# A change to a kernel

A Trainium2 kernel in raw Bass. Each change is traced through the code before it is run; then its result is given, and at the end why.

## The inputs

From the reference program:

~~~python
D_MODEL = 2048
BATCH = 1
SEQ = 256
DEPTH = 2
D_MIX = D_MODEL
RET_HEADS = 4
RET_DIM = D_MIX // 4
RET_HEAD_DIM = RET_DIM // RET_HEADS
RET_CHUNK = 128
ROPE_BASE = 10000.0
HG_HEADS = 4
HG_DIM = D_MIX // 4
HG_HEAD_DIM = HG_DIM // HG_HEADS
HG_CHUNK = 64
M_DIM = D_MIX - RET_DIM - HG_DIM
M_HEAD_DIM = 64
M_HEADS = M_DIM // M_HEAD_DIM
M_GROUPS = 2
M_STATE = 128
M_CONV = 4
M_CHUNK = 128
M_CONV_DIM = M_DIM + 2 * M_GROUPS * M_STATE
D_FF = 4 * D_MODEL
DEEPNORM_ALPHA = (2 * DEPTH) ** 0.25
DEEPNORM_BETA = (8 * DEPTH) ** -0.25
LN_EPS = 1e-5
RMS_EPS = 1e-6
N_ADA = 6
IN_SPLITS = (RET_DIM, RET_DIM, RET_DIM, RET_DIM,
             HG_DIM, HG_DIM, HG_DIM, HG_DIM,
             M_DIM, M_CONV_DIM, M_HEADS)
IN_COLS = 4 * RET_DIM + 4 * HG_DIM + M_DIM + M_CONV_DIM + M_HEADS
kernel_name = "hymba_style_ret_hgrn2_ssd_deepnorm_adaln"
_drawn_inputs = setup_inputs
def setup_inputs(seed: int = 0) -> dict:
    key = jax.random.key(seed)
    ks = jax.random.split(key, 20)
    f32 = jnp.float32
    nrm = lambda k, shp, s: jax.random.normal(k, shp, f32) * s
    dt0 = jnp.exp(jax.random.uniform(ks[12], (DEPTH, M_HEADS), f32, math.log(1e-3), math.log(1e-1)))
    return {
        "x": nrm(ks[0], (BATCH, SEQ, D_MODEL), 1.0),
        "c": nrm(ks[1], (BATCH, D_MODEL), 1.0),
        "positions": jnp.tile(jnp.arange(SEQ, dtype=jnp.int32)[None], (BATCH, 1)),
        "lb_logits": nrm(ks[2], (DEPTH, HG_DIM), 0.1),
        "w_in": nrm(ks[3], (DEPTH, D_MODEL, IN_COLS), D_MODEL ** -0.5),
        "w_out": nrm(ks[4], (DEPTH, D_MIX, D_MODEL), D_MIX ** -0.5 * DEEPNORM_BETA),
        "w_ada": nrm(ks[5], (DEPTH, D_MODEL, N_ADA * D_MODEL), 0.3 * D_MODEL ** -0.5),
        "b_ada": nrm(ks[6], (DEPTH, N_ADA * D_MODEL), 0.02),
        "ln_g": 1.0 + nrm(ks[7], (DEPTH, 2, D_MODEL), 0.02),
        "ln_b": nrm(ks[8], (DEPTH, 2, D_MODEL), 0.02),
        "hg_norm_w": 1.0 + nrm(ks[9], (DEPTH, HG_DIM), 0.02),
        "m_conv_w": nrm(ks[10], (DEPTH, M_CONV, M_CONV_DIM), M_CONV ** -0.5),
        "m_conv_b": nrm(ks[11], (DEPTH, M_CONV_DIM), 0.02),
        "m_dt_bias": dt0 + jnp.log(-jnp.expm1(-dt0)),
        "m_a_log": jnp.log(jax.random.uniform(ks[13], (DEPTH, M_HEADS), f32, 1.0, 16.0)),
        "m_d": 1.0 + nrm(ks[14], (DEPTH, M_HEADS), 0.02),
        "m_norm_w": 1.0 + nrm(ks[15], (DEPTH, M_DIM), 0.02),
        "w1": nrm(ks[16], (DEPTH, D_MODEL, D_FF), D_MODEL ** -0.5),
        "w2": nrm(ks[17], (DEPTH, D_FF, D_MODEL), D_FF ** -0.5 * DEEPNORM_BETA),
    }
def setup_inputs(seed=0):
    import zlib
    import numpy as np
    out = dict(_drawn_inputs(seed))
    spreads = {}
    factors = {'lb_logits': 5.962, 'hg_norm_w': 8.0, 'm_conv_b': 5.687, 'm_d': 8.0, 'm_norm_w': 7.327}
    for name, (base, spread) in spreads.items():
        noise = np.random.default_rng([zlib.crc32(name.encode()), seed]).standard_normal(out[name].shape)
        drawn = base * np.exp(spread * noise) if base else spread * noise
        out[name] = __import__('jax').numpy.asarray(drawn.astype(out[name].dtype))
    for name, factor in factors.items():
        out[name] = (out[name] * factor).astype(out[name].dtype)
    return out
~~~

## The kernel

This version passes the check below. Parts that the changes do not touch are left out, as marked.

~~~python
import math
from contextlib import ExitStack
import numpy as np
import concourse.bass as bass
from concourse import mybir
ALU = mybir.AluOpType
ACT = mybir.ActivationFunctionType
AX = mybir.AxisListType
F32 = mybir.dt.float32
F32R = mybir.dt.float32r
BF16 = mybir.dt.bfloat16
I32 = mybir.dt.int32
ds = bass.ds
P = 128
D = 2048
SEQ = 256
DEPTH = 2
KT = D // P
DFF = 4 * D
# ... lines 20 to 26 stand in the diff
NUNIT = NPASS * KT
FF0 = 9
TAIL, LAST_TAIL = 4, 6
H_AT = {0: 0, 1: 1, 2: 2, 4: 3, 6: 4, 8: 5, 10: 6, 12: 7}
# ... lines 31 to 33 left out
ALPHA = (2 * DEPTH) ** 0.25
# ... lines 35 to 50 stand in the diff
C1 = 6.28125
# ... lines 52 to 54 left out
K_ID, K_TRI, K_DG = 0, 128, 128 + 384
K_KEEP = K_DG + 1024
K_ML = K_KEEP
K_LM, K_FREQ = K_ML + 9 * 128, K_ML + 9 * 128 + 1024
K_ALL = K_FREQ + 64
T_C, T_HGW, T_CB, T_MNW, T_CW, T_LB, T_LNG, T_LNB = 192, 208, 216, 240, 256, 352, 360, 408
def constants():
# ... lines 62 to 78 left out
    for h in range(4):
        lg = float(np.float32(math.log(1.0 - 2.0 ** (-5 - h))))
        k[:, K_DG + h * SEQ:K_DG + (h + 1) * SEQ] = np.where(i >= t, np.exp(lg * np.maximum(i - t, 0)), 0.0) * P ** -0.5
    expo = np.linspace(0.0, 1.0, 64, dtype=np.float32)
# ... lines 83 to 89 stand in the diff
            size = int(np.prod(shape[1:])) * (2 if dt == BF16 else 4)
            if at is None:
                at = place["at"]
                place["at"] += (size + 31) // 32 * 32
            t = nc.alloc_sbuf_tensor_at(name, shape, dt, offset=at)
            return t
# ... lines 96 to 101 stand in the diff
        T2h = sb("T2h", [P, KT, SEQ], F32R)
# ... lines 103 to 105 left out
        RAW = sb("RAW", [P, RAW_SLOTS, UW])
# ... lines 107 to 109 left out
        ACC = sb("ACC", [P, UW])
        K = sb("K", [P, K_KEEP])
        MLR = sb("MLR", [P, 9 * P], F32R)
        LM = sb("LM", [P, 8 * P], BF16)
        COS = sb("COS", [P, 2, 64])
        SIN = sb("SIN", [P, 2, 64])
        PT = sb("PT", [P, 456])
        ADA = sb("ADA", [P, DEPTH * 96])
        CT = sb("CT", [P, KT])
# ... lines 119 to 123 left out
        SC = sb("SC", [P, 2, KT])
        SH = sb("SH", [P, 2, KT])
# ... lines 126 to 142 left out
        SSQ = sb("SSQ", [P, 8])
        DTC = sb("DTC", [P, 2, 2, 16])
# ... lines 145 to 152 left out
        def W(name, kb, shape, dt=F32):
            return sb(name, shape, dt, at=w_at + kb * KB)
# ... lines 155 to 193 left out
        TX = W("TX", 0, [P, 4, SEQ])
# ... lines 195 to 198 left out
        GB = W("GB", 16, [P, D])
# ... lines 200 to 207 stand in the diff
        FREQ = W("FREQ", 12, [P, 64])
        POSI = sb("POSI", [P, 2], I32, at=w_at + 13 * KB)
        POSF = W("POSF", 14, [P, 2])
        ANG = W("ANG", 16, [P, 2, 64])
        RND = W("RND", 17, [P, 2, 64])
        S2 = W("S2", 18, [P, 2, 64])
        E16 = W("E16", 19, [P, KT])
        LX = W("LX", 20, [P, 8])
        LMX = W("LMX", 21, [P, 4])
        AL = W("AL", 22, [16, DEPTH])
        PS = ctx.enter_context(nc.psum_tensor("PS", [P, 8, 512], F32))
        PB = [PS[:, i, :] for i in range(8)]
        class Signal:
            def __init__(self, name, per=0, first=0):
                self.sem = ctx.enter_context(nc.semaphore(name))
# ... lines 223 to 250 stand in the diff
        rs_in = Signal("rs_in", 5)
# ... lines 252 to 261 left out
        hg_lo = Signal("hg_lo", 1)
# ... lines 263 to 321 left out
        pro_in = Signal("pro_in")
        pro_x = Signal("pro_x")
        pro_T = Signal("pro_T")
        pro_pt = Signal("pro_pt")
        pro_act = Signal("pro_act")
        pro_c = Signal("pro_c")
        pro_cT = Signal("pro_cT")
        pro_k = Signal("pro_k")
        pro_lm = Signal("pro_lm")
        pro_dve = Signal("pro_dve")
# ... lines 332 to 340 left out
        w_in_r = w_in.rearrange("l k n -> (l k) n")
        w_out_r = w_out.rearrange("l k n -> (l k) n")
        w_ada_r = w_ada.rearrange("l k n -> (l k) n")
# ... lines 344 to 350 left out
        ones = K[:, K_TRI + P:K_TRI + P + 1]
# ... lines 352 to 366 left out
        def work(p, b):
            return PB[4 * (1 - p % 2) + b]
        def split_unit(g, m):
            return m < 2 * KT and (g > 0 or m >= KT)
        def ff_pass(g, m):
            if split_unit(g, m):
                return 10 + m // 8
# ... lines 374 to 383 stand in the diff
            return (a - 64) % ADR_SLOTS
# ... lines 385 to 395 stand in the diff
            before = sum(u <= n for u in BY_POOL[layer])
            if by_pool(layer, n):
                return lo_pool.sem, lo_pool.at(layer, before)
            return lo_done.sem, lo_done.at(layer, n + 1 - before)
# ... lines 400 to 406 stand in the diff
            return width(n // KT) if n < FF0 * KT else UW
# ... lines 408 to 411 left out
        def _(sp):
            def ada_load(a):
                q, k = divmod(a, 16)
                if a >= 64 + ADR_SLOTS:
                    sp.wait_ge(ada_mac.sem, ada_added(a - ADR_SLOTS))
                row, col = ADA_SEQ[q] // 12 * D + k * P, ADA_SEQ[q] % 12 * UW
                sp.dma_start(ADR[:, adr_slot(a), :], w_ada_r[row:row + P, col:col + UW]
# ... lines 419 to 443 stand in the diff
                            src = w_out_r[ds(layer * D + OUT_ORDER[kt] * P, P), (p - 7) * UW:(p - 6) * UW]
# ... lines 445 to 461 left out
            for i in range(8):
                r, ch = divmod(i, 4)
                sp.wait_ge(x_out.sem, i + 1)
                cols = slice(ch * 512, (ch + 1) * 512)
                sp.dma_start(out_r[:, r, cols], X[:, r, cols]).then_inc(out_done.sem, 16)
            sp.wait_ge(out_done.sem, 16 * 8)
        @block.gpsimd
        def _(pool):
            link = Order(pool, order["pool"])
            pool.memset(EPS[:, :], LN_EPS)
# ... lines 472 to 485 stand in the diff
                    pool.wait_ge(gated.sem, gated.at(layer, k + b + 1))
                    xc = X[:, r, col:col + 512]
                    pool.tensor_tensor(xc, xc, Y4[:, b, :], ALU.add).then_inc(x_add.sem, 1)
# ... lines 489 to 546 left out
        def _(act):
# ... lines 548 to 565 left out
            for dst, src in ((CS[:, :], c.rearrange("b (t p) -> (b t) p", p=P)), (K[:, 0:P], consts[:, 0:P])):
# ... lines 567 to 572 stand in the diff
                act.dma_start(dst, src, allow_slow_non_contiguous=True).then_inc(pro_in.sem, 16)
            act.wait_ge(pro_T.sem, 1)
# ... lines 575 to 585 stand in the diff
                act.wait_ge(unit_done.sem, unit_done.at(layer, n + 1) - W_SLOTS)
                act.activation(WH[:, wh_slot(layer, n), 0:w], RAW[:, k, 0:w], ACT.Copy).then_inc(hi_done.sem, 1)
            def t_out(tt_, src, k, dst, hi_sig, scale, bias):
                for j in range(2):
# ... lines 590 to 593 left out
                    act.activation(dst[:, j, :], cols, ACT.Identity, bias=b, scale=s).then_inc(hi_sig.sem, 1)
            def h_tiles(layer, s, b):
                if b == 0:
                    act.wait_ge(cols_set.sem, cols_set.at(layer, s + 1))
                if b == 0:
                    act.wait_ge(xT_first.sem, xT_first.at(layer, s + 1))
                for j in range(2):
                    if b or j:
                        act.wait_ge(xT.sem, xT.at(layer, 8 * s + b + 1))
                    kt = 2 * b + j
                    cols = x_bank(layer, s, kt)[:, j * SEQ:(j + 1) * SEQ]
                    bias, scale = SH[:, s, kt:kt + 1], SC[:, s, kt:kt + 1]
# ... lines 606 to 611 stand in the diff
                act.wait_ge(t2_T.sem, t2_T.at(layer, which))
# ... lines 613 to 633 left out
            def layer_norm(layer, s, n):
# ... lines 635 to 641 left out
                if 2 * layer + s + 1 < 2 * DEPTH:
# ... lines 643 to 649 stand in the diff
# ... lines 650 to 673 left out
            def conv_tap3(layer, p, src, dst, first, count):
                act.wait_ge(set_free.sem, set_free.at(layer, p + 1))
                for j in range(count):
                    t = first + j
                    act.activation(dst[:, j, :], src[:, j, :], ACT.Identity, bias=cCB[:, t:t + 1],
                                   scale=cCW[:, 3, t:t + 1]).then_inc(cv_in.sem, 1)
            def hg_out(layer, i, p):
# ... lines 681 to 683 left out
# ... lines 684 to 717 stand in the diff
# ... lines 718 to 842 left out
        def _(dve):
            link = Order(dve, order["dve"])
            tt, ts, stt = dve.tensor_tensor, dve.tensor_scalar, dve.scalar_tensor_tensor
            def ada_mul(a):
                q, k = divmod(a, 16)
# ... lines 848 to 854 stand in the diff
                    ins = stt(ACC[:, :], w, CT[:, k:k + 1], ACC[:, :], ALU.mult, ALU.add)
                ins.then_inc(ada_mac.sem, 1)
            def ada_out(sum_count, col, bank_ap):
                dve.wait_ge(ada_sum.sem, sum_count)
# ... lines 859 to 865 stand in the diff
                    ins = stt(gb, work(p, 2 + h)[:, :], 1.0, gb, ALU.add, ALU.add)
                ins.then_inc(ada_cols.sem, 1)
            def conditioning_out(q, p, b):
# ... lines 869 to 882 stand in the diff
                dve.tensor_copy(cMNW[:, :], PT[:, ds(layer * 8 + T_MNW, 8)])
                dve.tensor_copy(cCW[:, :, :], PT[:, ds(layer * 48 + T_CW, 48)])
                dve.tensor_copy(cLB[:, :], LBT[:, ds(layer * 4, 4)])
                dve.tensor_copy(cOML[:, :], OML[:, ds(layer * 4, 4)])
                dve.tensor_copy(cMD[:, :], MD[:, ds(layer * 16, 16)])
                dve.tensor_copy(cDTB[:, :], DTB[:, ds(layer, 1)])
                dve.tensor_copy(cNA[:, :], NA[:, ds(layer, 1)])
            def tables():
# ... lines 891 to 904 left out
                ts(ANG[:, :, :], ANG[:, :, :], 3.1415925, -3.1415925, ALU.min, ALU.max).then_inc(pro_dve.sem, 1)
            def tables_end():
                dve.wait_ge(pro_act.sem, 5)
                ts(NA[:, :], AL[:, :], -1.0, None, ALU.mult)
                link(tt(LMX[:, :], LX[:, 0:4], LX[:, 4:8], ALU.add))
                link(dve.reciprocal(LMX[:, :], LMX[:, :]))
                dve.memset(LBT[:, 0:4], 0.0)
                link(tt(LBT[:, 4:8], LX[:, 4:8], LMX[:, :], ALU.mult))
# ... lines 913 to 944 stand in the diff
                tt(WL[:, k, 0:w], RAW[:, k, 0:w], WH[:, wh_slot(layer, n), 0:w].bitcast(F32),
                   ALU.subtract).then_inc(lo_done.sem, 1)
# ... lines 947 to 949 left out
            def h_lo(layer, s, b):
                for kt in (2 * b, 2 * b + 1):
                    t_lo(TX, hT_tx, hT_tx.at(layer, 16 * s + kt + 1), kt, HTh[:, kt, :], HTl[:, kt, :], hT_ready)
# ... lines 953 to 1094 left out
            def sub_layer_cols(layer, s):
                a0, li = layer * 96 + 48 * s, 2 * layer + s - 1
                dve.wait_ge(ada_cols.sem, cols_at(layer, 3 + 6 * s))
                sc, sh, shift = SC[:, s, :], SH[:, s, :], ADA[:, ds(a0, 16)]
                if li < 0:
                    ts(sc, ADA[:, ds(a0 + 16, 16)], 1.0, None, ALU.add)
                    dve.tensor_copy(sh, shift).then_inc(cols_set.sem, 1)
                else:
                    link(ts(sc, ADA[:, ds(a0 + 16, 16)], 1.0, None, ALU.add))
                    link(tt(sh, sc, PT[:, T_LNB + 16 * li:T_LNB + 16 * li + 16], ALU.mult))
                    tt(sh, sh, shift, ALU.add)
                    tt(sc, sc, PT[:, T_LNG + 16 * li:T_LNG + 16 * li + 16], ALU.mult).then_inc(cols_set.sem, 1)
# ... lines 1107 to 1116 left out
            def hg_mask(layer, i, p):
# ... lines 1118 to 1124 left out
                    dve.wait_ge(hg_o.sem, hg_o.at(layer, i))
# ... lines 1126 to 1144 stand in the diff
                            lo_split(layer, n + AHEAD)
# ... lines 1146 to 1149 left out
                        if at == (8, 11):
                            sub_layer_cols(layer, 1)
# ... lines 1152 to 1161 stand in the diff
                                ts(fh, fh, cOML[:, h:h + 1], cLB[:, h:h + 1], ALU.mult, ALU.add
# ... lines 1163 to 1169 stand in the diff
                            ins.then_inc(hg_lo.sem, 1)
# ... lines 1171 to 1348 left out
        def _(pe):
            mm, tr = pe.matmul, pe.transpose
            def ada_sums(mac_count, bank_ap):
                pe.wait_ge(ada_mac.sem, mac_count)
                for i in range(8):
                    ins = mm(bank_ap[:, i:i + 1], ACC[:, i * P:(i + 1) * P], ones, start=True, stop=True)
                ins.then_inc(ada_sum.sem, 1)
            def gate_sums(mac_count, p):
                pe.wait_ge(ada_mac.sem, mac_count)
                for h in range(2):
                    ins = mm(work(p, 2 + h)[:, :], ones_all, ACC[:, h * 512:(h + 1) * 512], start=True, stop=True)
# ... lines 1360 to 1373 stand in the diff
            for j, rows in enumerate((P, P, 104, 96)):
# ... lines 1375 to 1377 left out
            def x_transpose(layer, s, b):
                if b >= 4:
                    pe.wait_ge(hT_tx.sem, hT_tx.at(layer, 16 * s + 2 * (b - 4) + 2))
                if b == 3 and (layer or s):
                    pe.wait_ge(hT_tx.sem, hT_tx.at(layer, 16 * s + 2))
                pe.wait_ge(x_ready.sem, x_ready.at(layer, 6 * s + (2 if b == 0 else 4 if b < 4 else 6)) - 6)
                for j in range(2):
                    for r in range(2):
                        kt = 2 * b + j
                        ins = tr(x_bank(layer, s, kt)[:, j * SEQ + r * P:j * SEQ + (r + 1) * P],
                                 X[:, r, kt * P:(kt + 1) * P], ident)
# ... lines 1389 to 1411 stand in the diff
                for i, (a, w) in enumerate(((HTh, WH), (HTh, WL), (HTl, WH))):
                    if i == 0:
                        pe.wait_ge(hT_hi.sem, hT_hi.at(layer, 16 * s + kt + 1))
                    if i == 2:
                        pe.wait_ge(hT_ready.sem, hT_ready.at(layer, 16 * s + kt + 1))
                    for j in range(8):
                        dst = bank(p, j // 2)[:, (j % 2) * SEQ:(j % 2 + 1) * SEQ]
                        ins = mm(dst, w[:, slot[w is WL], j * P:(j + 1) * P], a[:, kt, :],
                                 start=first and i == 0 and j % 2 == 0, stop=last and i == 2, skip_group_check=True)
                ins.then_inc(unit_done.sem, 1)
# ... lines 1422 to 1513 left out
            def rows_to_t2(src, bank_of, n):
                for j in range(n):
                    for r in range(2):
# ... lines 1517 to 1526 stand in the diff
                    if p == 3:
                        pe.wait_ge(hg_ms.sem, hg_ms.at(layer, 4))
                        pe.wait_ge(hg_sx.sem, hg_sx.at(layer, 2))
                    if p == 4:
# ... lines 1531 to 1540 left out
                        pe.wait_ge(t2_hi.sem, t2_hi.at(layer, 16))
# ... lines 1542 to 1552 stand in the diff
                                    ins = tr(work(1, t)[:, h * P:(h + 1) * P], E[:, 2 * h + t, :], ident)
                            ins.then_inc(hg_logT.sem, 1)
                        if p in (2, 3) and kt in HG_X:
                            i = (p - 2) * 4 + HG_X.index(kt)
                            if i == 0:
                                pe.wait_ge(hg_lo.sem, hg_lo.at(layer, 1))
# ... lines 1559 to 1686 left out
                for g in range(GROUPS):
                    for m in range(4 * KT):
# ... lines 1689 to 1720 left out
                        if n in ADA_DUE[layer]:
# ... lines 1722 to 1727 left out
                            else:
# ... lines 1729 to 1735 stand in the diff
                mm(work(15, ch)[:, :], ident, LNB[:, ch * 512:(ch + 1) * 512], start=True, stop=False)
# ... lines 1737 to 1742 left out
def kernel(**inputs):
# ... lines 1744 to 1747 left out
    arrays, args = {}, []
    for name in _INS + ["consts"]:
# ... lines 1750 to 1755 stand in the diff
    return r.results[0]["out_0"]
~~~

## The check

Each version is built for the chip and then run in the instruction-level simulator with its race detector on. The run must end, and the outputs must be finite and agree with the reference within bounds. A version can fail by a data race, a semaphore race, a deadlock, NaN or inf, wrong values, a read of memory that it has not written, or a refusal by the build. The simulator fills memory that was never written with NaN and refuses most reads of bytes that still belong to an earlier tile.

## Change 1, to the kernel above

~~~diff
--- before.py
+++ after.py
@@ -20,7 +20,16 @@
 IN_COLS = 6672
 UW = 1024
 RAW_SLOTS, W_SLOTS, ADR_SLOTS = 9, 6, 3
-PRO_SLOTS = 16
+PRO_SLOTS = 4
+FIRST = [[(1, 1), (0, 0), (0, 1), (1, 0)] if 1 <= b <= 4 else [(0, 0), (0, 1), (1, 0), (1, 1)] for b in range(8)]
+FIRST_TILES = [(b, 2 * b + j, which) for b in range(8) for j, which in FIRST[b]]
+BY_TENSOR = [4 * b for b in range(1, 5)]
+BY_VECTOR = [i for i in range(32) if i not in BY_TENSOR]
+FIRST_UNITS = [[(0, 2 * b), (0, 2 * b + 1)] + ([(1, 2 * b - 8), (1, 2 * b - 7)] if b >= 4 else []) for b in range(8)]
+FIRST_ORDER = [u for units in FIRST_UNITS for u in units]
+EARLY = len(FIRST_ORDER)
+PASS0_END = FIRST_ORDER.index((0, 15)) + 1
+PRE = {1: 8, 3: 9, 4: 10, 8: 12, 9: 13, 11: 14, 15: 15}
 AHEAD = 4
 ADA_LAG = 5
 NPASS = 25
@@ -35,16 +44,17 @@
 LN_EPS, RMS_EPS = 1e-5, 1e-6
 ADA_SEQ = [0, 1, 2, 3, 6, 7, 8, 9, 4, 5, 10, 11, 12, 13, 14, 15, 18, 19, 20, 21, 16, 17, 22, 23]
 ADA_POS = {q: s for s, q in enumerate(ADA_SEQ)}
-ADA_PLAN = [[(6, 0, 18), (7, 19, 34), (8, 35, 50), (9, 75, 92), (4, 93, 106), (5, 107, 134),
+ADA_PLAN = [[(6, 24, 35), (7, 36, 50), (8, 51, 92), (9, 93, 106), (4, 107, 125), (5, 126, 140),
              (10, 144, 172), (11, 173, 195), (12, 196, 220), (13, 221, 248), (14, 249, 266),
              (15, 267, 292), (18, 293, 315), (19, 316, 340), (20, 341, 364), (21, 365, 392)],
             [(16, 80, 106), (17, 107, 134), (22, 144, 172), (23, 173, 195)]]
+SPARSE = [51, 54, 57, 60, 63, 67, 71, 75, 78, 80, 82, 84, 85, 87, 89, 91]
 ADA_AT = [{}, {}]
 ADA_DUE = [{due: q for q, _, due in plan} for plan in ADA_PLAN]
 for plan, at_ in zip(ADA_PLAN, ADA_AT):
     for q_, n0, due in plan:
         for k_ in range(16):
-            at_.setdefault(n0 + k_ * (due - n0) // 16, []).append(16 * ADA_POS[q_] + k_)
+            at_.setdefault(SPARSE[k_] if q_ == 8 else n0 + k_ * (due - n0) // 16, []).append(16 * ADA_POS[q_] + k_)
 COL0 = [2048, 3072, 5120, 6144, 0, 1024, 4096]
 OUT_ORDER = [4, 5, 6, 7, 0, 1, 2, 3] + list(range(8, 16))
 TWO_PI = 2 * math.pi
@@ -83,7 +93,7 @@
     k[:, K_FREQ:K_FREQ + 64] = np.float32(1.0) / (np.float32(10000.0) ** expo)
     return k
 def hybrid_trunk(nc, x, c, positions, lb_logits, w_in, w_out, w_ada, b_ada, ln_g, ln_b, hg_norm_w,
-                 m_conv_w, m_conv_b, m_dt_bias, m_a_log, m_d, m_norm_w, w1, w2, consts, out):
+                 m_conv_w, m_conv_b, m_dt_bias, m_a_log, m_d, m_norm_w, w1, w2, consts, ada_first, x_turned, out):
     with ExitStack() as ctx:
         place = {"at": (nc.sbuf_base + 63) // 64 * 64}
         def sb(name, shape, dt=F32, at=None):
@@ -96,6 +106,7 @@
         base = place["at"]
         X = sb("X", [P, 2, D])
         DIAG = sb("DIAG", [P, P], at=place["at"])
+        XT = sb("XT", [P, KT, 2, SEQ], at=place["at"])
         HT = sb("HT", [P, KT, 2, SEQ], F32R)
         HTh, HTl = HT[:, :, 0, :], HT[:, :, 1, :]
         t2h_at = place["at"]
@@ -200,8 +211,8 @@
         LNB = W("LNB", 24, [P, D])
         Y4 = W("Y4", 0, [P, 4, 512])
         FS, SQ = Y4[:, 0:2, :], Y4[:, 2:4, :]
-        PACC = [[ACC, W("ACC2", 24, [P, UW])], [W("ACC3", 28, [P, UW]), W("ACC4", 4, [P, UW])]]
-        RAW2 = sb("RAW2", [P, PRO_SLOTS - RAW_SLOTS, UW], at=t2h_at)
+        FT = sb("FT", [P, PRO_SLOTS, D], at=t2h_at)
+        CROW = W("CROW", 24, [P, D])
         ST = W("ST", 0, [P, 4, P])
         CS = W("CS", 3, [KT, P])
         LMs = W("LMs", 8, [P, 1024])
@@ -223,28 +234,35 @@
                 self.per, self.first = per, first
             def at(self, layer, count):
                 return self.first + layer * self.per + count
-        raw_in = [Signal(f"raw_in{i}", 0, 16 * 64 // PRO_SLOTS) for i in range(RAW_SLOTS)]
-        raw2_in = [Signal(f"raw2_in{i}") for i in range(PRO_SLOTS - RAW_SLOTS)]
+        raw_in = [Signal(f"raw_in{i}") for i in range(RAW_SLOTS)]
+        pro_tile = [Signal(f"pro_tile{i}") for i in range(PRO_SLOTS)]
+        pro_crow = Signal("pro_crow")
+        pro_silu = Signal("pro_silu")
+        pro_xt = Signal("pro_xt")
+        pro_ct = Signal("pro_ct")
+        pro_dot = Signal("pro_dot")
+        pro_pe = Signal("pro_pe")
+        pro_cols = Signal("pro_cols")
         hi_done = Signal("hi_done", NUNIT)
         lo_done = Signal("lo_done", NUNIT - len(BY_POOL[0]))
         lo_pool = Signal("lo_pool", len(BY_POOL[0]))
         unit_done = Signal("unit_done", NUNIT, W_SLOTS)
         set_free = Signal("set_free", 7)
         ada_in = [Signal(f"ada_in{i}") for i in range(ADR_SLOTS)]
-        ada_mac = Signal("ada_mac", 192, 64 + 2)
-        ada_sum = Signal("ada_sum", 12, 4)
-        ada_cols = Signal("ada_cols", 12, 4)
+        ada_mac = Signal("ada_mac")
+        ada_sum = Signal("ada_sum")
+        ada_cols = Signal("ada_cols")
         ada_total = Signal("ada_total")
         tail = Signal("tail", 6)
         x_ready = Signal("x_ready", 12, 6)
         x_res = Signal("x_res", 2)
         x_out = Signal("x_out")
-        xT = Signal("xT", 16)
-        xT_first = Signal("xT_first", 2)
+        xT = Signal("xT", 16, -8)
+        xT_first = Signal("xT_first", 2, -1)
         hT_hi = Signal("hT_hi", 32)
         hT_tx = Signal("hT_tx", 32)
         hT_ready = Signal("hT_ready", 32)
-        cols_set = Signal("cols_set", 2)
+        cols_set = Signal("cols_set", 2, -1)
         t2_T = Signal("t2_T", 3)
         t2_hi = Signal("t2_hi", 16)
         t2_ready = Signal("t2_ready", 16)
@@ -374,10 +392,16 @@
             return FF0 if m < KT else 12 + m // KT
         def ff_sums(layer, g, a):
             return ff_sum.at(layer, 8 * g - 4 + 2 * (a + 1))
+        def pre(layer, kt):
+            return (1, kt if layer else PRE[kt])
         def is_gate(q):
             return q % 12 // 2 in (2, 5)
+        def summed(q):
+            return ADA_POS[q] + 1 - 4
+        def blocks_of(q):
+            return 16 * summed(q)
         def cols_at(layer, q):
-            return ADA_POS[12 * layer + q] + 1
+            return summed(12 * layer + q)
         def x_bank(layer, s, kt):
             return work(s * FF0, 3 if kt == 1 and (layer or s) else kt // 2 % 4)
         def adr_slot(a):
@@ -385,11 +409,11 @@
         def ada_arrived(a):
             return ada_in[adr_slot(a)].sem, 16 * ((a - 64) // ADR_SLOTS + 1)
         def ada_added(a):
-            return a + 1 + 2
-        def pro_slot(a):
-            i = a % PRO_SLOTS
-            return (RAW[:, i, :], raw_in[i].sem) if i < RAW_SLOTS else (RAW2[:, i - RAW_SLOTS, :],
-                                                                        raw2_in[i - RAW_SLOTS].sem)
+            return a + 1 - 64
+        def tile_used(i):
+            if i in BY_TENSOR:
+                return pro_pe.sem, BY_TENSOR.index(i) + 1
+            return pro_dot.sem, BY_VECTOR.index(i) + 1
         def by_pool(layer, n):
             return n in BY_POOL[layer]
         def lo_ready(layer, n):
@@ -400,7 +424,7 @@
         def raw_slot(layer, n):
             return (layer * NUNIT + n) % RAW_SLOTS
         def raw_landed(layer, n):
-            return raw_in[0].first + 16 * ((layer * NUNIT + n) // RAW_SLOTS + 1)
+            return 16 * ((layer * NUNIT + n) // RAW_SLOTS + 1)
         def wh_slot(layer, n):
             return (layer * NUNIT + n) % W_SLOTS
         def unit_width(n):
@@ -419,25 +443,33 @@
                              ).then_inc(ada_in[adr_slot(a)].sem, 16)
             def raw_load(layer, n, src):
                 slot = raw_slot(layer, n)
-                if layer == 0 and n < RAW_SLOTS:
-                    sp.wait_ge(ada_mac.sem, 2 + 64 - PRO_SLOTS + n + 1)
-                else:
+                if layer or n >= RAW_SLOTS:
                     sp.wait_ge(unit_done.sem, unit_done.at(layer, n + 1) - RAW_SLOTS)
                 if len(src.shape) == 3:
                     dst = RAW[:, slot, :].rearrange("p (t n) -> p t n", t=2)
                 else:
                     dst = RAW[:, slot, 0:src.shape[1]]
                 sp.dma_start(dst, src).then_inc(raw_in[slot].sem, 16)
-            for a in range(64):
-                if a >= PRO_SLOTS:
-                    sp.wait_ge(ada_mac.sem, a - PRO_SLOTS + 3)
-                dst, arrived = pro_slot(a)
-                sp.dma_start(dst, w_ada_r[(a % 16) * P:(a % 16 + 1) * P, (a // 16) * UW:(a // 16 + 1) * UW]
-                             ).then_inc(arrived, 16)
+            sp.dma_start(CROW[:, :], c.squeeze(0).partition_broadcast(P)).then_inc(pro_crow.sem, 16)
+            n = 0
+            for b in range(8):
+                for i in range(4 * b, 4 * b + 4):
+                    if i >= PRO_SLOTS:
+                        sp.wait_ge(*tile_used(i - PRO_SLOTS))
+                    sp.dma_start(FT[:, i % PRO_SLOTS, :], ada_first[i]).then_inc(pro_tile[i % PRO_SLOTS].sem, 16)
+                    if i % 8 == 0:
+                        t0 = i // 2
+                        sp.dma_start(XT[:, t0:t0 + 4, 1, :], x_turned[t0 * P:(t0 + 4) * P, :].rearrange(
+                            "(t p) n -> p t n", p=P)).then_inc(pro_xt.sem, 16)
+                for p, kt in FIRST_UNITS[b]:
+                    raw_load(0, n, w_in_r[kt * P:(kt + 1) * P, COL0[p]:COL0[p] + UW])
+                    n += 1
             for layer in range(DEPTH):
                 for p in range(FF0):
                     for kt in range(KT):
                         n = p * KT + kt
+                        if layer == 0 and n < EARLY:
+                            continue
                         if p < 7:
                             src = w_in_r[ds(layer * D + kt * P, P), COL0[p]:COL0[p] + width(p)]
                         else:
@@ -472,14 +504,15 @@
             pool.memset(RV[:, :], 1.0)
             pool.memset(RR[:, :], 1.0).then_inc(unit_done.sem, W_SLOTS)
             pool.memset(IDLE[:, :], 0.0)
-            pool.memset(SSQ[:, :], 1.0).then_inc(ada_mac.sem, 2)
+            pool.memset(SSQ[:, :], 1.0)
+            pool.wait_ge(pro_dot.sem, 14)
+            for dst, src in ((LMs[:, :], consts[:, K_LM:K_LM + 1024]), (MLR[:, :], consts[:, K_ML:K_LM]),
+                             (K[:, K_DG:], consts[:, K_DG:K_KEEP])):
+                pool.dma_start(dst, src).then_inc(pro_k.sem, 16)
+            pool.wait_ge(pro_dot.sem, len(BY_VECTOR))
             pool.dma_start(X[:, :, :], x_r).then_inc(pro_x.sem, 16)
             pool.wait_ge(pro_x.sem, 16)
             pool.memset(NMR[:, :], 0.0).then_inc(x_ready.sem, 6)
-            pool.wait_ge(ada_mac.sem, 64 + 2)
-            for dst, src in ((LMs[:, :], consts[:, K_LM:K_LM + 1024]), (MLR[:, :], consts[:, K_ML:K_LM]),
-                             (K[:, K_DG:], consts[:, K_DG:K_KEEP])):
-                pool.dma_start(dst, src).then_inc(pro_k.sem, 16)
             def add_y(layer, k, half):
                 for b in range(4):
                     r, col = b // 2, half * UW + (b % 2) * 512
@@ -567,6 +600,8 @@
                 act.dma_start(dst, src).then_inc(pro_c.sem, 16)
             for dst, src in first:
                 act.dma_start(dst, src).then_inc(pro_st.sem, 16)
+            act.wait_ge(pro_crow.sem, 16)
+            act.activation(CROW[:, :], CROW[:, :], ACT.Silu).then_inc(pro_silu.sem, 1)
             act.wait_ge(pro_cT.sem, 1)
             act.activation(E16[:, :], PB[0][:, 0:KT], ACT.Exp, scale=-1.0).then_inc(pro_act.sem, 1)
             for dst, src in loads:
@@ -575,11 +610,6 @@
             act.activation(PT[:, :], PB[1][:, 0:456], ACT.Copy).then_inc(pro_pt.sem, 1)
             act.wait_ge(pro_in.sem, 16 * 6)
             act.activation(AL[:, :], AL[:, :], ACT.Exp).then_inc(pro_act.sem, 1)
-            act.wait_ge(pro_dve.sem, 1)
-            act.activation(LX[:, :], LX[:, :], ACT.Exp).then_inc(pro_act.sem, 1)
-            act.wait_ge(pro_dve.sem, 2)
-            act.activation(SIN[:, :, :], ANG[:, :, :], ACT.Sin).then_inc(pro_act.sem, 1)
-            act.activation(S2[:, :, :], ANG[:, :, :], ACT.Sin, scale=0.5).then_inc(pro_act.sem, 1)
             def hi_split(layer, n):
                 w, k = unit_width(n), raw_slot(layer, n)
                 act.wait_ge(raw_in[k].sem, raw_landed(layer, n))
@@ -606,6 +636,16 @@
                     act.activation(HTh[:, kt, :], cols, ACT.Identity, bias=bias, scale=scale).then_inc(hT_hi.sem, 1)
                     if kt >= 4:
                         act.wait_ge(hT_ready.sem, hT_ready.at(layer, 16 * s + kt - 3))
+                    act.activation(TX[:, kt % 4, :], cols, ACT.Identity, bias=bias, scale=scale
+                                   ).then_inc(hT_tx.sem, 1)
+            def first_tiles(b):
+                act.wait_ge(pro_cols.sem, b + 1)
+                act.wait_ge(pro_xt.sem, 16 * (b // 2 + 1))
+                for kt in (2 * b, 2 * b + 1):
+                    cols, bias, scale = XT[:, kt, 1, :], SH[:, 0, kt:kt + 1], SC[:, 0, kt:kt + 1]
+                    act.activation(HTh[:, kt, :], cols, ACT.Identity, bias=bias, scale=scale).then_inc(hT_hi.sem, 1)
+                    if kt >= 4:
+                        act.wait_ge(hT_ready.sem, hT_ready.at(0, kt - 3))
                     act.activation(TX[:, kt % 4, :], cols, ACT.Identity, bias=bias, scale=scale
                                    ).then_inc(hT_tx.sem, 1)
             def t2_chunk(layer, which, p, banks, kt0, count0, weights=None):
@@ -643,7 +683,7 @@
                     h_tiles(layer + s, 1 - s, 0)
                 next_split(layer, n + 1)
             def evacuate(layer, p):
-                act.wait_ge(unit_done.sem, unit_done.at(layer, KT * (p + 1)))
+                act.wait_ge(unit_done.sem, unit_done.at(layer, KT * (p + 1) if layer or p else PASS0_END))
                 halves = [(r, h) for r in range(2) for h in range(2)]
                 if p == 0:
                     act.activation(QT[:, 0:2, :], bank(0, 0)[:, :], ACT.Copy)
@@ -684,34 +724,47 @@
                 act.activation(LF[:, t, h * P:(h + 1) * P], o, ACT.Copy)
                 act.activation(HJ[:, :], o, ACT.Square, accum_out=SSQ[:, t * 4 + h:t * 4 + h + 1]
                                ).then_inc(hg_oe.sem, 1)
+            act.wait_ge(pro_pt.sem, 1)
             act.activation(ACT_IDLE[:, :], PT[:, 0:1], ACT.Identity)
-            for n in range(2):
-                hi_split(0, n)
-            h_tiles(0, 0, 0)
-            for n in range(2, W_SLOTS):
+            n = 0
+            for b in range(8):
+                first_tiles(b)
+                for _ in FIRST_UNITS[b]:
+                    hi_split(0, n)
+                    n += 1
+                if b == 1:
+                    act.wait_ge(pro_dve.sem, 1)
+                    act.activation(LX[:, :], LX[:, :], ACT.Exp).then_inc(pro_act.sem, 1)
+                    act.wait_ge(pro_dve.sem, 2)
+                    act.activation(SIN[:, :, :], ANG[:, :, :], ACT.Sin).then_inc(pro_act.sem, 1)
+                    act.activation(S2[:, :, :], ANG[:, :, :], ACT.Sin, scale=0.5).then_inc(pro_act.sem, 1)
+            for n in range(EARLY, EARLY + AHEAD):
                 hi_split(0, n)
             for layer in range(DEPTH):
                 for p in range(FF0):
                     for kt in range(KT):
                         n = p * KT + kt
+                        if layer == 0 and n < EARLY:
+                            continue
                         if W_SLOTS <= n + AHEAD < FF0 * KT + 2:
                             hi_split(layer, n + AHEAD)
                         at = (p, kt)
                         if p == 0 and kt % 2 == 0 and kt < 14:
                             h_tiles(layer, 0, kt // 2 + 1)
-                        if at == (1, 3) and layer == 0:
+                        if at == (1, 15) and layer == 0:
+                            act.wait_ge(pro_x.sem, 16)
                             for r in range(2):
                                 act.activation(X[:, r, :], X[:, r, :], ACT.Copy, scale=ALPHA)
                         if at == (8, 6):
                             scale_ln(layer, 0)
-                        if at == (1, 1) and layer == 0:
+                        if at == pre(layer, 1) and layer == 0:
                             act.wait_ge(pro_lm.sem, 1)
-                        if kt == 1 and 1 <= p <= 7:
+                        if at == pre(layer, 1) or kt == 1 and 2 <= p <= 7:
                             evacuate(layer, p - 1)
-                        if at == (1, 4):
+                        if at == pre(layer, 4):
                             act.wait_ge(hg_f.sem, hg_f.at(layer, 4))
                             act.activation(E[:, :, :], EQ[:, :, :], ACT.Ln).then_inc(hg_lnf.sem, 1)
-                        if at == (1, 9):
+                        if at == pre(layer, 9):
                             act.wait_ge(hg_logT.sem, hg_logT.at(layer, 1))
                             act.activation(LFh[:, 0, :], work(1, 0)[:, :], ACT.Copy)
                             act.activation(LFh[:, 1, :], work(1, 1)[:, :], ACT.Copy).then_inc(hg_log.sem, 1)
@@ -848,7 +901,7 @@
                 w = ADR[:, adr_slot(a), :]
                 dve.wait_ge(*ada_arrived(a))
                 if k == 0:
-                    dve.wait_ge(ada_sum.sem, q)
+                    dve.wait_ge(ada_sum.sem, q - 4)
                     ins = ts(ACC[:, :], w, CT[:, 0:1], None, ALU.mult)
                 else:
                     dve.wait_ge(ada_mac.sem, ada_added(a - 1))
@@ -859,7 +912,7 @@
                 tt(ADA[:, ds(col, 8)], bank_ap[:, 0:8], PT[:, ds(col, 8)], ALU.add).then_inc(ada_cols.sem, 1)
             def gate_out(q, p):
                 layer, s, half = q // 12, q % 12 // 6, q % 2
-                dve.wait_ge(ada_sum.sem, ADA_POS[q] + 1)
+                dve.wait_ge(ada_sum.sem, summed(q))
                 dve.wait_ge(gb_in[half].sem, gb_in[half].at(layer, 16 * (s + 1)))
                 for h in range(2):
                     gb = GB[:, half * UW + h * 512:half * UW + (h + 1) * 512]
@@ -869,14 +922,14 @@
                 if is_gate(q):
                     gate_out(q, p)
                 elif q in turned:
-                    dve.wait_ge(ada_sum.sem, ADA_POS[q] + 1)
+                    dve.wait_ge(ada_sum.sem, summed(q))
                     at = 4 * (1 - p % 2) + 2
                     dve.tensor_reduce(TOTAL[:, :], PS[:, at:at + 2, :].rearrange("p b (i k) -> p (b i) k", k=P), AX.X,
                                       ALU.add).then_inc(ada_total.sem, 1)
                     dve.wait_ge(ada_total.sem, turned.index(q) + 1)
                     tt(ADA[:, ds(q * 8, 8)], TOTAL[:, :], PT[:, ds(q * 8, 8)], ALU.add).then_inc(ada_cols.sem, 1)
                 else:
-                    ada_out(ADA_POS[q] + 1, q * 8, work(p, b))
+                    ada_out(summed(q), q * 8, work(p, b))
             def layer_cols(layer):
                 dve.tensor_copy(cHGW[:, :], PT[:, ds(layer * 4 + T_HGW, 4)])
                 dve.tensor_copy(cCB[:, :], PT[:, ds(layer * 12 + T_CB, 12)])
@@ -913,32 +966,6 @@
                 ts(OML[:, :], LBT[:, :], -1.0, 1.0, ALU.mult, ALU.add)
                 link(tt(S2[:, :, :], S2[:, :, :], S2[:, :, :], ALU.mult))
                 link(ts(COS[:, :, :], S2[:, :, :], -2.0, 1.0, ALU.mult, ALU.add))
-            dve.wait_ge(pro_act.sem, 1)
-            link(ts(E16[:, :], E16[:, :], 1.0, None, ALU.add))
-            link(dve.reciprocal(E16[:, :], E16[:, :]))
-            link(tt(CT[:, :], E16[:, :], PB[0][:, 0:KT], ALU.mult))
-            for a in range(64):
-                if a == 32:
-                    tables()
-                if a == 16:
-                    dve.wait_ge(pro_pt.sem, 1)
-                if a == 40:
-                    tables_end()
-                    layer_cols(0)
-                block_, arrived = pro_slot(a)
-                chains = 2 if a < 48 else 1
-                acc, k = PACC[a // 16 % 2][a % chains], a % 16
-                dve.wait_ge(arrived, 16 * (a // PRO_SLOTS + 1))
-                if k < chains:
-                    if a >= 32:
-                        dve.wait_ge(ada_sum.sem, a // 16 - 1)
-                    ins = ts(acc[:, :], block_, CT[:, k:k + 1], None, ALU.mult)
-                else:
-                    dve.wait_ge(ada_mac.sem, a + 3 - chains)
-                    ins = stt(acc[:, :], block_, CT[:, k:k + 1], acc[:, :], ALU.mult, ALU.add)
-                ins.then_inc(ada_mac.sem, 1)
-                if a >= 16 and a % 16 == 8:
-                    ada_out(a // 16, (a // 16 - 1) * 8, PB[3])
             def lo_split(layer, n):
                 w, k = unit_width(n), raw_slot(layer, n)
                 dve.wait_ge(hi_done.sem, hi_done.at(layer, n + 1))
@@ -1126,19 +1153,59 @@
                 link(tt(MS[:, 0:4, :], MS[:, 0:4, :], MS[:, 4:8, :], ALU.add))
                 link(tt(MS[:, 0:2, :], MS[:, 0:2, :], MS[:, 2:4, :], ALU.add))
                 tt(SM[:, :], MS[:, 0, :], MS[:, 1, :], ALU.add).then_inc(hg_sm.sem, 1)
-            lo_split(0, 0)
+            def dot(i):
+                _, kt, which = FIRST_TILES[i]
+                w = FT[:, i % PRO_SLOTS, :]
+                dve.wait_ge(pro_tile[i % PRO_SLOTS].sem, 16 * (i // PRO_SLOTS + 1))
+                stt(w, w, 1.0, CROW[:, :], ALU.mult, ALU.mult, accum_out=ADA[:, ds(16 * which + kt, 1)]
+                    ).then_inc(pro_dot.sem, 1)
+            def first_cols(b):
+                dve.wait_ge(pro_dot.sem, sum(i < 4 * b + 4 for i in BY_VECTOR))
+                k = 2 * b
+                tt(SH[:, 0, k:k + 2], ADA[:, ds(k, 2)], PT[:, ds(k, 2)], ALU.add)
+                if 4 * b in BY_TENSOR:
+                    stt(SC[:, 0, k:k + 1], ADA[:, ds(16 + k, 1)], 1.0, PT[:, ds(16 + k, 1)], ALU.add, ALU.add)
+                    dve.wait_ge(pro_pe.sem, BY_TENSOR.index(4 * b) + 1)
+                    ins = stt(SC[:, 0, k + 1:k + 2], PB[7][:, b:b + 1], 1.0, PT[:, ds(17 + k, 1)], ALU.add, ALU.add)
+                else:
+                    ins = stt(SC[:, 0, k:k + 2], ADA[:, ds(16 + k, 2)], 1.0, PT[:, ds(16 + k, 2)], ALU.add, ALU.add)
+                ins.then_inc(pro_cols.sem, 1)
+            dve.wait_ge(pro_silu.sem, 1)
+            n = 0
+            for b in range(8):
+                for i in range(4 * b, 4 * b + 4):
+                    if i in BY_VECTOR:
+                        dot(i)
+                    if i == 0:
+                        dve.wait_ge(pro_act.sem, 1)
+                        link(ts(E16[:, :], E16[:, :], 1.0, None, ALU.add))
+                        link(dve.reciprocal(E16[:, :], E16[:, :]))
+                        tt(CT[:, :], E16[:, :], PB[0][:, 0:KT], ALU.mult).then_inc(pro_ct.sem, 1)
+                if b == 0:
+                    dve.wait_ge(pro_pt.sem, 1)
+                first_cols(b)
+                for _ in FIRST_UNITS[b]:
+                    lo_split(0, n)
+                    n += 1
+                h_lo(0, 0, b)
+                if b == 1:
+                    tables()
+                if b == 2:
+                    tables_end()
+                    layer_cols(0)
+                if b == 7:
+                    dve.wait_ge(pro_k.sem, 16 * 3)
+                    dve.tensor_copy(LM[:, :], LMs[:, :]).then_inc(pro_lm.sem, 1)
+            for n in range(EARLY, EARLY + AHEAD):
+                lo_split(0, n)
             ada_out(4, 24, PB[3])
-            sub_layer_cols(0, 0)
-            for n in range(1, 4):
-                lo_split(0, n)
-            h_lo(0, 0, 0)
-            for n in range(4, W_SLOTS):
-                lo_split(0, n)
             for layer in range(DEPTH):
                 for p in range(FF0):
                     for kt in range(KT):
                         n = p * KT + kt
                         at = (p, kt)
+                        if layer == 0 and n < EARLY:
+                            continue
                         if p in (2, 3) and kt in HG_M:
                             hg_mask(layer, (p - 2) * 4 + HG_M.index(kt), p)
                         if (layer or n + AHEAD >= W_SLOTS) and n + AHEAD < FF0 * KT + 2:
@@ -1152,10 +1219,7 @@
                         if n - 2 in ADA_DUE[layer]:
                             q = ADA_DUE[layer][n - 2]
                             conditioning_out(q, p, ada_bank(n - 2))
-                        if at == (0, 12) and layer == 0:
-                            dve.wait_ge(pro_k.sem, 16 * 3)
-                            dve.tensor_copy(LM[:, :], LMs[:, :]).then_inc(pro_lm.sem, 1)
-                        if at == (1, 3):
+                        if at == pre(layer, 3):
                             dve.wait_ge(set_free.sem, set_free.at(layer, 1))
                             for h in range(4):
                                 fh = EQ[:, 2 * h:2 * h + 2, :]
@@ -1163,7 +1227,7 @@
                                    ).then_inc(hg_f.sem, 1)
                             dve.wait_ge(hg_f.sem, hg_f.at(layer, 4))
                             ts(KTt[:, :, :], EQ[:, :, :], -1.0, 1.0, ALU.mult, ALU.add).then_inc(hg_k.sem, 1)
-                        if at == (1, 11):
+                        if at == pre(layer, 11):
                             dve.wait_ge(hg_log.sem, hg_log.at(layer, 1))
                             for t in range(2):
                                 ins = tt(LFl[:, t, :], work(1, t)[:, :], LFh[:, t, :].bitcast(F32), ALU.subtract)
@@ -1360,14 +1424,14 @@
                 ins.then_inc(ada_sum.sem, 1)
             def conditioning_sums(q, p, b):
                 if is_gate(q):
-                    gate_sums(16 * (ADA_POS[q] + 1) + 2, p)
+                    gate_sums(blocks_of(q), p)
                 elif q in turned:
-                    pe.wait_ge(ada_mac.sem, 16 * (ADA_POS[q] + 1) + 2)
+                    pe.wait_ge(ada_mac.sem, blocks_of(q))
                     for i in range(8):
                         ins = tr(work(p, 2 + i // 4)[:, i % 4 * P:(i % 4 + 1) * P], ACC[:, i * P:(i + 1) * P], ident)
                     ins.then_inc(ada_sum.sem, 1)
                 else:
-                    ada_sums(16 * (ADA_POS[q] + 1) + 2, work(p, b))
+                    ada_sums(blocks_of(q), work(p, b))
             pe.wait_ge(pro_c.sem, 16 * 2)
             tr(PB[0][:, 0:KT], CS[:, :], ident[0:KT, 0:KT]).then_inc(pro_cT.sem, 1)
             pe.wait_ge(pro_st.sem, 16 * 10)
@@ -1389,23 +1453,13 @@
                     if b == 0 and j == 0:
                         ins.then_inc(xT_first.sem, 1)
                 ins.then_inc(xT.sem, 1)
-            for q in range(4):
-                if q:
-                    pe.wait_ge(ada_cols.sem, q)
-                else:
-                    pe.wait_ge(pro_in.sem, 16 * 6)
-                if q == 3:
-                    pe.wait_ge(ada_mac.sem, 60 + 2)
-                    for b in range(4):
-                        x_transpose(0, 0, b)
-                pe.wait_ge(ada_mac.sem, 16 * (q + 1) + 2)
-                for i in range(8):
-                    cols = slice(i * P, (i + 1) * P)
-                    even, odd = PACC[q % 2]
-                    ins = mm(PB[3][:, i:i + 1], even[:, cols], ones, start=True, stop=q == 3)
-                    if q < 3:
-                        ins = mm(PB[3][:, i:i + 1], odd[:, cols], ones, start=False, stop=True)
-                ins.then_inc(ada_sum.sem, 1)
+            def first_dot(b):
+                i = 4 * b
+                pe.wait_ge(pro_tile[i % PRO_SLOTS].sem, 16 * (i // PRO_SLOTS + 1))
+                for k in range(KT):
+                    ins = mm(PB[7][:, b:b + 1], FT[:, i % PRO_SLOTS, k * P:(k + 1) * P], CT[:, k:k + 1], start=k == 0,
+                             stop=k == KT - 1)
+                ins.then_inc(pro_pe.sem, 1)
             def first_unit(layer, s, n, p, kt, first, last):
                 pe.wait_ge(*lo_ready(layer, n))
                 slot = (wh_slot(layer, n), raw_slot(layer, n))
@@ -1517,10 +1571,21 @@
                         ins = tr(bank_of(j // 2)[:, (j % 2) * SEQ + r * P:(j % 2) * SEQ + (r + 1) * P],
                                  src[:, r, j * P:(j + 1) * P], ident)
                 ins.then_inc(t2_T.sem, 1)
+            pe.wait_ge(pro_ct.sem, 1)
+            n = 0
+            for b in range(8):
+                if 4 * (b + 1) in BY_TENSOR:
+                    first_dot(b + 1)
+                for p, kt in FIRST_UNITS[b]:
+                    if p == 0:
+                        first_unit(0, 0, n, 0, kt, kt == 0, kt == KT - 1)
+                    else:
+                        unit(0, n, n, 1, kt, (HTh, HTl), "rows", kt == 0, False)
+                    n += 1
             for layer in range(DEPTH):
                 for p in range(FF0):
                     kind = "bc" if p == 3 else "cols" if p in (0, 2) else "rows"
-                    if p == 1:
+                    if p == 1 and layer:
                         pe.wait_ge(hT_tx.sem, hT_tx.at(layer, 16))
                     if p >= 2:
                         pe.wait_ge(set_free.sem, set_free.at(layer, p - 1))
@@ -1542,11 +1607,13 @@
                     for kt in range(KT):
                         n = p * KT + kt
                         at = (p, kt)
+                        if layer == 0 and n < EARLY:
+                            continue
                         if n - 3 in ADA_DUE[layer]:
-                            pe.wait_ge(ada_cols.sem, ADA_POS[ADA_DUE[layer][n - 3]] + 1)
-                        if p == 0 and kt in H_AT and (layer or H_AT[kt] >= 4):
+                            pe.wait_ge(ada_cols.sem, summed(ADA_DUE[layer][n - 3]))
+                        if p == 0 and kt in H_AT:
                             x_transpose(layer, 0, H_AT[kt])
-                        if at == (1, 8):
+                        if at == pre(layer, 8):
                             pe.wait_ge(hg_lnf.sem, hg_lnf.at(layer, 1))
                             for h in range(4):
                                 for t in range(2):
@@ -1729,7 +1796,7 @@
                                 pe.wait_ge(gated.sem, gated.at(layer, g * 8 + 12))
                             conditioning_sums(ADA_DUE[layer][n], p, 3)
                         if n - 3 in ADA_DUE[layer]:
-                            pe.wait_ge(ada_cols.sem, ADA_POS[ADA_DUE[layer][n - 3]] + 1)
+                            pe.wait_ge(ada_cols.sem, summed(ADA_DUE[layer][n - 3]))
             pe.wait_ge(ln_gb_in.sem, ln_gb_in.at(DEPTH - 1, 64))
             pe.wait_ge(gated.sem, gated.at(DEPTH - 1, 36))
             for ch in range(4):
@@ -1750,6 +1817,15 @@
         a = constants() if name == "consts" else np.ascontiguousarray(inputs[name])
         arrays[f"in_{name}"] = a
         args.append(nc.dram_tensor(f"in_{name}", a.shape, mybir.dt.from_np(a.dtype), kind="ExternalInput").ap())
+    rows = np.ascontiguousarray(inputs["w_ada"][0, :, 0:2 * D])
+    tiles = []
+    for _, kt, which in FIRST_TILES:
+        w = rows[:, which * D + kt * P:which * D + (kt + 1) * P]
+        tiles.append(w.reshape(KT, P, P).transpose(1, 0, 2).reshape(P, D) if len(tiles) in BY_TENSOR else w.T)
+    laid = {"ada_first": np.ascontiguousarray(np.stack(tiles)), "x_turned": np.ascontiguousarray(inputs["x"][0].T)}
+    for name, a in laid.items():
+        arrays[f"in_{name}"] = a
+        args.append(nc.dram_tensor(f"in_{name}", a.shape, mybir.dt.from_np(a.dtype), kind="ExternalInput").ap())
     args.append(nc.dram_tensor("out_0", (1, SEQ, D), F32, kind="ExternalOutput").ap())
     hybrid_trunk(nc, *args)
     r = _run(nc, [arrays], core_ids=[0])
~~~

### Trace

1. The hunks in order.
 - Constants: `PRO_SLOTS` 16→4; `FIRST`, `BY_TENSOR`, `FIRST_ORDER`, `EARLY`, `PRE`, `SPARSE` added; `ADA_PLAN` rescheduled.
 - Memory: `XT` on `HT`'s bytes, `FT` at `t2h_at`, `CROW` at W+24 KB; `RAW2` and `PACC` dropped.
 - Signals: `pro_*` added; `ada_mac`, `ada_sum`, `ada_cols` lose their bases and per-layer counts; `xT`, `xT_first`, `cols_set` get negative bases; `raw_in` loses its base.
 - Helpers: `summed`, `blocks_of`, `tile_used`, `pre`; `raw_landed` rebased.
 - SP: loads `CROW`, 32 tiles of `FT`, `x_turned` into `XT`, and 24 early units.
 - Pool: constants and x loads now wait on `pro_dot`.
 - ACT: silu on `CROW`, `first_tiles`, reordered splits and evacuation.
 - DVE: the 64-block sum loop is removed; `dot` and `first_cols` are added; the lead-in before the main loop is rewritten around `ada_out(4, 24, PB[3])`.
 - PE: the four-trip sum loop is removed; `first_dot` into `PB[7]` and the early units are added.
 - Host: `ada_first` and `x_turned` are built and passed.

2. Early order. `FIRST_UNITS[0..3]` give (0,0)..(0,7). `FIRST_UNITS[4]` gives (0,8),(0,9),(1,0),(1,1), and the last is (0,14),(0,15),(1,6),(1,7). `EARLY` is 16+8=24. `PASS0_END` is the index of (0,15) plus 1, which is 21+1=22. The main loops skip `n < EARLY`, so they resume at n=24, which is (1,8). That equals `PRE[1]=8`, where pass 0 is evacuated after `PASS0_END` units. The sets agree, and each unit is run once.

3. Does the x load damage `HT`? `XT[:, kt, 1, :]` lies on `HTl[:, kt]`. ACT reads it for `HTh` and again for `TX`, whose write ends in `.then_inc(hT_tx.sem, 1)`. `t_lo` is given `hT_tx.at(layer, 16 * s + kt + 1)` before `HTl` is written. For kt=0 that is 1, for kt=15 it is 16. `HTh` is the other half of each row and `DIAG` covers only its first 512 bytes. The alias closes on that `hT_tx` argument, although `t_lo`'s body is left out.

4. Tile ring. Tile 4 goes to slot 0 after `tile_used(0)`, `pro_dot`≥1. Tile 8 waits `tile_used(4)`, `pro_pe`≥1, raised by `first_dot(1)`. Tile 31 waits tile 27, whose rank in `BY_VECTOR` is 27−4=23, so `pro_dot`≥24. The consumer waits `16 * (i // PRO_SLOTS + 1)`: 16 for tile 3, 32 for tile 4, 128 for tile 31. One semaphore per slot and one load in flight per slot keep these counts exact. The refill closes on `sp.wait_ge(*tile_used(i - PRO_SLOTS))`.

5. `FT` takes 4·2048·4 = 32 KB at `t2h_at`; `RAW2` took 28 KB. `T2h` takes 16 KB of the region and lines 103 to 105, which hold its neighbours, are left out. The total cannot be formed, so no finding rests on it.

6. First dots on PE. `first_dot(b+1)` runs at b=0..3 and writes `PB[7][:, 1]` to `PB[7][:, 4]`. DVE's `first_cols(b)` reads `PB[7][:, b:b+1]` after `pro_pe`≥b, so the bytes read are complete. `start=True` for the next column clears bits and not data, by the Trainium skill's page on PSUM, so the earlier column survives.
 Is the bank shared at one time? `first_dot(2)` waits for tile 8. That tile is issued after `pro_pe`≥1 and after tile 7's issue, which needed only dot 3. Before it on PE stand the units of b=0, which need DVE's b=0 work. `first_cols(1)` comes after dots 5, 6 and 7. No printed wait makes `first_dot(2)` follow that read. A PE write and a DVE read of bank 7 can therefore meet at disjoint columns, which the same page calls a collision. In usual timing tile 8 arrives well after tile 7, behind two raw loads, so the overlap is possible and not certain.

7. Does pass 1 overwrite `PB[7]` before `first_cols(4)` has read it? Unit (1,0) has n=10. If DVE makes its low split, as `lo_split(0, n)` does, that comes after `first_cols(4)` on the strict-FIFO queue and ends in `lo_done`. `BY_POOL`'s contents are left out; the printed lead-in gives every n below 28 to DVE.

8. Counts after the rebase. `summed(6)` is 4+1−4 = 1 and `blocks_of(6)` is 16. `ada_added(64)` is 64+1−64 = 1. `ada_mul` for `ADA_SEQ` position 4 waits `ada_sum` ≥ q−4 = 0, and position 5 waits 1. The first sum on PE is due at n=35 and raises `ada_sum` to 1. For `ADA_SEQ` positions from 4 on, these numbers agree.

9. Waits tied to the removed blocks. The old PE loop ended each of four trips with `ins.then_inc(ada_sum.sem, 1)`, and the old DVE loop consumed three of the results before the lead-in consumed the fourth with `ada_out(4, 24, PB[3])`. The hunk removes the PE loop, the DVE loop and `sub_layer_cols(0, 0)`. Is that fourth consumer removed as well? It is not: `ada_out(4, 24, PB[3])` is an unmarked line between the added `lo_split(0, n)` and the removed `sub_layer_cols(0, 0)`, so it stays.

10. What does it wait for? `ada_out` begins with `dve.wait_ge(ada_sum.sem, sum_count)`, so `ada_sum` ≥ 4. The base of 4 was only in the `Signal` arithmetic and never put a value in the semaphore. The printed increments of `ada_sum` are in `ada_sums`, `gate_sums` and `conditioning_sums`, all reached through `conditioning_sums`. In layer 0 these are due at n=35, 50, 92 and 106, so four need PE to reach n=106.

11. Can PE get there with DVE stopped? At n=35 PE runs `conditioning_sums` for q=6, which waits `ada_mac` ≥ `blocks_of(6)`, that is 16. With Pool's `.then_inc(ada_mac.sem, 2)` and the prologue loop gone, the printed increment of `ada_mac` is `ada_mul`'s, on DVE. `ADA_AT` places its blocks from n=24 on, in DVE's main loop, after the waiting line. DVE has also made low splits only through n=27 (`EARLY + AHEAD`), so PE stops near n=28 unless Pool supplies some. Either way `ada_mac` stays at 0 and `ada_sum` at 0. DVE waits for PE's fourth sum, and PE waits for products that DVE issues later. The cycle is closed on every schedule.

12. If that wait were met, the line would also add an old bank to `ADA[24:32]` and raise `ada_cols` by one too many. The stop comes first.

13. Weighing. The stale `ada_out(4, 24, PB[3])` stops DVE for ever, certainly, right after the early units. The unordered bank 7 accesses of step 6 come earlier in time but depend on timing or on how a checker treats disjoint columns. The forecast is a hang at the `ada_sum` ≥ 4 wait, with a bank conflict as the second possibility.

Verdict before the run: it deadlocks (chance of passing: 3 in 100).

### Result

The version failed with a data race.

~~~text
PsumBankConflict: PSUM bank conflict (core 0): PE WRITE(PS) and the earlier DVE READ(PS) both use PSUM bank 7, partitions 0-31, and nothing orders them: the earlier instruction is DVE instruction #19 and engine PE is only synchronized with DVE instructions through #13.
Prior Instruction I-6252 : DVE TensorScalarPtr wait:S[pro_pe]>=1 out=[dt.float32@SC_73_set+3:[[32, 128], [1, 1]]] in=[dt.float32@PS_set+3585:[[4096, 128], [1, 1]], 1, dt.float32@PT_65_set+19:[[456, 128], [1, 1]]] op0=AluOpType.add reverse0=False op1=AluOpType.add reverse1=False apply_transpose=False is_tensor_scalar_addr=False is_scalar_tensor_tensor=True is_tensor_tensor_scan=False negate_second_output=False  update:S[pro_cols]++1
Current Instruction I-10825 :  PE Matmult wait:S[pro_tile0]>=48 out=[dt.float32@PS_set+3586:[[4096, 128], [1, 1]]] in=[dt.float32@CT_67_set:[[16, 128], [1, 1]], dt.float32@FT_147_set:[[8192, 128], [1, 128]]] start_tensor_calc=True stop_tensor_calc=False tile_size=(128, 128) tile_position=(0, 0) 
~~~

## Trying a fix

Step 6: `first_dot(2)` (`pro_tile0` ≥ 48, column 3586) is unordered after DVE #19, `first_cols(1)`, reading column 3585; PE knows only #13. It needs `pro_cols` ≥ b, as do dots 3 and 4. Steps 9 to 11's stale `ada_out(4, 24, PB[3])` must go too.

~~~diff
--- before.py
+++ after.py
@@ -1199,5 +1199,4 @@
             for n in range(EARLY, EARLY + AHEAD):
                 lo_split(0, n)
-            ada_out(4, 24, PB[3])
             for layer in range(DEPTH):
                 for p in range(FF0):
@@ -1456,4 +1455,5 @@
             def first_dot(b):
                 i = 4 * b
+                pe.wait_ge(pro_cols.sem, b)
                 pe.wait_ge(pro_tile[i % PRO_SLOTS].sem, 16 * (i // PRO_SLOTS + 1))
                 for k in range(KT):
~~~

`first_cols(b - 1)` raises `pro_cols` to b on its last read, so every later `first_dot(b)` starts after it. That read needs dots through tile 4b−1 and `pro_pe` ≥ b−1, and no cycle is seen. Without the stale call `ada_cols` counts 1 for q=6 and 4 for q=9, as `summed` expects. The risk is a fault in the left-out `ada_load` placement or the aliases of the W region, which the first stop hid. Chance of passing: 68 in 100.

The patched version failed with a data race.

~~~text
PsumBankConflict: PSUM bank conflict (core 0): PE WRITE(PS) and the earlier Activation READ(PS) both use PSUM bank 0, partitions 0-31, and nothing orders them: the earlier instruction is Activation instruction #98 and engine PE is only synchronized with Activation instructions through #96. Two engines may not access one 2048-byte PSUM bank within the same 32-partition quadrant at the same time, reads included and whether or not their bytes overlap (here partitions 0-127 on Activation and 0-127 on PE): the bank is one single-ported RAM per partition and the hardware does not arbitrate. On trn2 the NEFF runs to completion and NRT reports TRAINIUM_NC_ERROR_TYPE_PSUM_COLLISION (NRT_EXEC_COMPLETED_WITH_ERR, code 1004), a colliding read can return corrupted data and a colliding Activation or DVE write is mostly dropped; measured for every pairing of a PE write, an Activation read or write and a DVE read or write in one block, clean across quadrants and across banks. Order the two with a semaphore wait, or put them on different banks. (neuron-cc's scheduler fences such pairs, in a pass conc
~~~

### A second try, on top of the first

The first fault is gone and the run no longer stops at the stale wait; a fault they hid shows. Bank 0 is `work(1, 0)`. `PRE` moved ACT's `LFh` copies from (1,9) to (1,13), n=29, after `hi_split(0, 33)`. Unit (2,0), n=32, likely writes bank 0 and learns through `lo_done` only of `hi_split(0, 32)`. If that split is #96, the next is #97 and the bank 0 copy #98. At (1,9) the copies preceded the split of unit 30. `set_free` 1 covers only pass 0's evacuation. DVE's `LFl` reads moved likewise from (1,11), just before `lo_split` of unit 32, to (1,15), after that of unit 35. Pass 2 must wait for both readers. `hg_lo` 1 follows DVE's last read, itself after `hg_log`, so that one wait supplies both.

~~~diff
--- before.py
+++ after.py
@@ -1590,4 +1590,6 @@
                     if p >= 2:
                         pe.wait_ge(set_free.sem, set_free.at(layer, p - 1))
+                    if p == 2:
+                        pe.wait_ge(hg_lo.sem, hg_lo.at(layer, 1))
                     if p == 3:
                         pe.wait_ge(hg_ms.sem, hg_ms.at(layer, 4))
~~~

Pass 2 now starts after the `LFh` and `LFl` reads of banks 0 and 1. No cycle is seen: DVE's (1,15) needs `hg_log`, which needs the transposes at (1,12), and `hi_split(0, 35)` needs 30 finished units, all before n=32. In layer 1 the same wait refers to (1,11). What remains is the moved conditioning sums, whose bank choice and waits are partly left out, and the `ada_load` placement. Chance of passing: 70 in 100.

The patched version passed the check.

The pass confirms the order of the bank 7 and bank 0 accesses; no hunk ran alone, nor did the version on a chip. "(1,15)" is false: `PRE[11]` is 14, so `LFl` follows the low split of unit 34. That (2,0) writes bank 0 rests on left-out `bank`, and the second message is cut before it names the two instructions, so it is inferred that Activation #98 is the `LFh` copy. The cure adds spare waits: `first_dot(1)` for `first_cols(0)`, giving up that overlap, and `hg_lo` in layer 1.

## Why change 1 failed

A bank is shared by 32-partition quadrant, so distinct columns do not help: the message and the Trainium skill's page on PSUM both say this. Before the change the sums into `PB[3]` were kept apart by `pe.wait_ge(ada_cols.sem, q)`, which followed DVE's read of the previous sum. The added dots had no such wait.

The second fault falls under the same rule, for a bank passed on to a new pass. Before the change no printed wait ahead of pass 2's first unit named the `work(1, t)` reads; the `hg_lo` wait already there stands at the first entry of `HG_X`, whose contents are left out. They stood early enough that the splits of pass 2's first unit, issued after them on ACT and DVE, carried the order through `lo_ready`. A read moved behind those splits needs its order from another wait, or a chain of waits and program order.

The PSUM page measures TensorE writes against VectorE reads of one bank and quadrant as a collision that also corrupts reads, disjoint columns included. On a chip the read could return wrong data whenever the two overlap; the overlap itself was not run.

The trace in hindsight. Step 13 went wrong. Step 6 had the pair exactly ("No printed wait makes `first_dot(2)` follow that read") but demoted it as "possible and not certain", arguing from when tile 8 arrives. The detector judges missing order, not likely overlap. Both instructions run in trip b=1 of their engines' loops, and DVE's `first_cols(2)` waits for the second dot (`pro_pe`≥2) before the `ada_out(4, 24, PB[3])` line, so the conflict had to be met first.

The hang of steps 9 to 11 was not run by itself; the patched version removes that line, consistent with it.

One place no step visited is where `PRE` moves the reads of `work(1, t)`. The first try's run met the ACT side. On DVE, `pre(layer, 11)` puts the read at (1,14) in layer 0, while `lo_split(layer, n + AHEAD)` for (2,0) is issued at (1,12). The `hg_lo` wait in the patched version covers both readers. Step 2 compared the unit sets and the evacuation point, but not the later entries of `PRE` with `AHEAD`.

To carry over. When several small matmul results share one PSUM bank at different columns, or a read of a bank is moved later, find a wait, or a chain of waits and program order, that puts each read before the next write to that bank and quadrant; if none exists, count it as a conflict without asking whether the timing makes it likely.
